# A change to a kernel

A Trainium2 kernel in Tile for eight cores. Each change is traced through the code before it is run; then its result is given, and at the end why.

## The inputs

From the reference program:

~~~python
D_MODEL = 2048
BATCH = 1
SEQ = 512
DEPTH = 1
D_MIX = D_MODEL
SSD_WIDTH = D_MIX // 2
ATT_WIDTH = D_MIX - SSD_WIDTH
SSD_HEAD_DIM = 64
SSD_HEADS = SSD_WIDTH // SSD_HEAD_DIM
SSD_GROUPS = 2
SSD_STATE = 128
SSD_CHUNK = 128
CONV_WIDTH = 4
CONV_CH = SSD_WIDTH + 2 * SSD_GROUPS * SSD_STATE
ATT_HEAD_DIM = 64
ATT_HEADS = ATT_WIDTH // ATT_HEAD_DIM
ATT_KV_HEADS = 4
ATT_GROUP = ATT_HEADS // ATT_KV_HEADS
KV_WIDTH = ATT_KV_HEADS * ATT_HEAD_DIM
CMP_BLOCK = 32
CMP_STRIDE = 16
CMP_HIDDEN = 256
SEL_BLOCK = 64
N_SELECT = 16
WINDOW = 512
Q_BLOCK = 128
N_BRANCH = 3
ROPE_THETA = 500000.0
ROPE_DIM = ATT_HEAD_DIM // 4
D_FF = -((-8 * D_MODEL) // (3 * 256)) * 256
NORM_EPS = 1e-6
NEG_INF = -1e30
FORCE_SCORE = 1e4
IN_WIDTHS = (SSD_WIDTH, CONV_CH, SSD_HEADS, ATT_WIDTH, KV_WIDTH, KV_WIDTH, KV_WIDTH, KV_WIDTH, KV_WIDTH, KV_WIDTH, ATT_HEADS * N_BRANCH)
D_IN = sum(IN_WIDTHS)
kernel_name = 'hymba_ssd_nsa_hybrid_block'
_drawn_inputs = setup_float32
def setup_float32(seed: int = 0) -> dict:
    key = jax.random.key(0)
    k = jax.random.split(key, 24)
    f32 = jnp.float32
    L = DEPTH
    def dense(kk, shape, fan_in):
        return jax.random.normal(kk, shape, f32) * fan_in ** -0.5
    def gain(kk, shape):
        return 1.0 + 0.05 * jax.random.normal(kk, shape, f32)
    dt = jnp.exp(jax.random.uniform(k[5], (L, SSD_HEADS), f32, math.log(1e-3), math.log(1e-1)))
    return {
        'x': jax.random.normal(k[0], (BATCH, SEQ, D_MODEL), f32),
        'attn_norm_w': gain(k[1], (L, D_MODEL)),
        'w_in': dense(k[2], (L, D_MODEL, D_IN), D_MODEL),
        'conv_w': dense(k[3], (L, CONV_WIDTH, CONV_CH), CONV_WIDTH),
        'conv_b': 0.01 * jax.random.normal(k[4], (L, CONV_CH), f32),
        'dt_bias': dt + jnp.log(-jnp.expm1(-dt)),
        'a_log': jnp.log(jax.random.uniform(k[6], (L, SSD_HEADS), f32, 1.0, 16.0)),
        'd_skip': 1.0 + 0.1 * jax.random.normal(k[7], (L, SSD_HEADS), f32),
        'ssd_norm_w': gain(k[8], (L, SSD_WIDTH)),
        'cmp_w1_k': dense(k[9], (L, CMP_BLOCK * ATT_HEAD_DIM, CMP_HIDDEN), CMP_BLOCK * ATT_HEAD_DIM),
        'cmp_w2_k': dense(k[10], (L, CMP_HIDDEN, ATT_HEAD_DIM), CMP_HIDDEN),
        'cmp_w1_v': dense(k[11], (L, CMP_BLOCK * ATT_HEAD_DIM, CMP_HIDDEN), CMP_BLOCK * ATT_HEAD_DIM),
        'cmp_w2_v': dense(k[12], (L, CMP_HIDDEN, ATT_HEAD_DIM), CMP_HIDDEN),
        'cmp_pe_k': 0.1 * jax.random.normal(k[13], (L, CMP_BLOCK, ATT_HEAD_DIM), f32),
        'cmp_pe_v': 0.1 * jax.random.normal(k[14], (L, CMP_BLOCK, ATT_HEAD_DIM), f32),
        'w_out': dense(k[15], (L, D_MIX, D_MODEL), D_MIX),
        'ffn_norm_w': gain(k[16], (L, D_MODEL)),
        'w_gate': dense(k[17], (L, D_MODEL, D_FF), D_MODEL),
        'w_up': dense(k[18], (L, D_MODEL, D_FF), D_MODEL),
        'w_down': dense(k[19], (L, D_FF, D_MODEL), D_FF),
        'final_norm_w': gain(k[20], (D_MODEL,)),
    }
def setup_float32(seed=0):
    import zlib
    import numpy as np
    out = dict(_drawn_inputs(seed))
    spreads = {}
    factors = {'conv_b': 6.661, 'cmp_pe_k': 33.153, 'cmp_pe_v': 3.48}
    for name, (base, spread) in spreads.items():
        noise = np.random.default_rng([zlib.crc32(name.encode()), seed]).standard_normal(out[name].shape)
        drawn = base * np.exp(spread * noise) if base else spread * noise
        out[name] = jnp.asarray(drawn.astype(out[name].dtype))
    for name, factor in factors.items():
        out[name] = (out[name] * factor).astype(out[name].dtype)
    return out
def setup_inputs():
    return {k: jnp.asarray(v).astype(jnp.bfloat16) for k, v in setup_float32(0).items()}
~~~

## The kernel

This version passes the check below. Parts that the changes do not touch are left out, as marked.

~~~python
import numpy as np
import ml_dtypes
from concourse import mybir
import concourse.bass as bass
BF = mybir.dt.bfloat16
F32 = mybir.dt.float32
ACT = mybir.ActivationFunctionType
ALU = mybir.AluOpType
AX = mybir.AxisListType
ALL = [list(range(8))]
EIGHT = ("core_a", "core_b", "hbm")
NEG = -float(2.0 ** 99)
# ... lines 13 to 26 left out
def _consts():
    bf = ml_dtypes.bfloat16
    ident = np.eye(128, dtype=np.float32)
# ... lines 30 to 46 left out
    end = np.arange(31) * 16 + 31
# ... lines 48 to 59 left out
    upper = np.where(i[:, None] <= i[None, :], 1.0, 0.0).astype(np.float32)
# ... lines 61 to 63 left out
def kernel(tc, ins, outs):
    nc = tc.nc
    V, S, G, T, SP = nc.vector, nc.scalar, nc.gpsimd, nc.tensor, nc.sync
# ... lines 67 to 69 left out
    cf_d = nc.inline_tensor(cf_np, name="cfp")
    id_d = nc.inline_tensor(id_np, name="idp")
    pid = SP.partition_id()
# ... lines 73 to 91 stand in the diff
        def weave(*gens):
            live = list(gens)
            while live:
                for x_ in list(live):
                    if next(x_, "end") == "end":
                        live.remove(x_)
        def seq(*gens):
            for x_ in gens:
                yield from x_
        def gate(tile, dep):
            V.tensor_copy(tile, dep)
        def collect(dsts, srcs, pats, key):
            with tc.collective(replica_groups=ALL, shared_outs=list(dsts), sems=len(dsts)) as cc:
                ns = [cc.remote_dma_broadcast_einops(d, s_, remote_sem=sm_, **{key: p_}) for d, s_, p_, sm_ in zip(dsts, srcs, pats, cc.sems)]
                for d, n, sm_ in zip(dsts, ns, cc.sems):
                    cc.wait_inc(sm_, n, acquire=[d])
        def ag(dst, src):
            collect([dst], [src], ["R p f -> S p R f"], "repeat")
        S.preload_act_table_set(EXPSET)
# ... lines 111 to 124 stand in the diff
            c = 0
            for st, n in parts:
                SP.dma_start(out=wt[nm][:, :, c:c + n], in_=wv[:, :, bass.ds(st, n)])
                c += n
                if nm != "ksw":
                    small()
# ... lines 131 to 133 left out
        upper = cf[:, 128:256]
        valid = cf[:, 256:257]
        mhalf = cf[:, 257:261]
        ident = idt[:]
        upad = {}
        for nm in "BCX":
            u = arp.tile([128, 515], BF, name="u" + nm, offset=125216 + 3072 + 1056 * "BCX".index(nm))
            V.memset(u[:, 0:3], 0.0)
            upad[nm] = u
        vpad = sb.tile([128, 4, 2, 2, 128], BF, name="vpad")
# ... lines 144 to 150 stand in the diff
        hidv = sb.tile([128, 2, 128], BF, name="hidv")
        kcvc = sb.tile([128, 512], BF, name="kcvc")
        ksw = sb.tile([128, 512], BF, name="ksw")
# ... lines 154 to 165 stand in the diff
        for i in range(2):
            q_ = med([128, 4, 128], BF, f"xtp{i}")
# ... lines 168 to 179 stand in the diff
        xav = xa[:].rearrange("p (t c) f -> p c t f", c=2)
        xbv = xb[:].bitcast(BF).rearrange("p (t c) f -> p c t f", c=2)
        def xTv(c, kk, ts):
            if kk < 4:
                return xav[:, c, ts, kk * 128:kk * 128 + 128]
            return xbv[:, c, ts, (kk - 4) * 128:(kk - 4) * 128 + 128]
        KO = [(c, kk) for kk in range(8) for c in range(2)]
        gate(wt["q"][0:1, 0, 0:1], payBb[0:1, 0:1])
        r0, ro = 0, {}
        cwv, cbv = ins["conv_w"][0], ins["conv_b"]
        smalls = []
        for nm, src, n in (("cwBC", cwv[:, 1024:1536].rearrange("w (s g c) -> w s g c", s=2, g=2)[:, :, bass.ds(g, 1), :].rearrange("w s o c -> w s (o c)"), 8),
                           ("cbBC", cbv[0, 1024:1536].rearrange("(s g c) -> s g c", s=2, g=2)[:, bass.ds(g, 1), :].rearrange("s o c -> s (o c)"), 2),
                           ("cwX", cwv[:, bass.ds(pid * 128, 128)], 4), ("cbX", cbv[:, bass.ds(pid * 128, 128)], 1),
                           ("pek", ins["cmp_pe_k"][0].rearrange("(t q) d -> t (q d)", q=2), 16), ("pev", ins["cmp_pe_v"][0].rearrange("(t q) d -> t (q d)", q=2), 16),
# ... lines 195 to 201 stand in the diff
            for _ in range(n):
                if smalls:
                    o_, i_ = smalls.pop(0)
                    SP.dma_start(out=o_, in_=i_)
# ... lines 206 to 208 left out
        def C(n, rows=128):
# ... lines 210 to 212 left out
        dtal = sb.tile([128, 4], BF, name="dtal")
        dskip = sb.tile([128, 1], BF, name="dskip")
        w1 = {}
        w2 = sb.tile([128, 2, 192], BF, name="w2")
        xo = sb.tile([128, 4, 256], BF, name="xo")
# ... lines 218 to 231 stand in the diff
            small()
            wload("kcvc", [(3600 + kvh * 64, 64), (3856 + kvh * 64, 64)])
            small()
            for i, s_ in enumerate("kv"):
# ... lines 236 to 244 left out
        GOFF = {("g", 0): (80160, 256), ("u", 0): (88352, 256), ("g", 256): (96544, 384), ("u", 256): (108832, 384)}
        def load_gu(lo, dep):
            for n in "gu":
                o_, w_ = GOFF[n, lo]
# ... lines 249 to 253 left out
        def load_gu5():
            wgu[5] = arp.tile([128, 16, 128], BF, name="wgu5", offset=121120)
            for i, n in enumerate(("w_gate", "w_up")):
                SP.dma_start(out=wgu[5][:, :, 64 * i:64 * i + 64], in_=ins[n][0].rearrange("(k p) c -> p k c", p=128)[:, :, 640:704])
        def rsqrt(dst, src, n, w):
            tmp = sb.tile([128, w], F32, name="rs_tmp", tag="rs_tmp", bufs=2)
# ... lines 260 to 270 stand in the diff
            S.activation(t[0:P], xh, ACT.Tanh)
            V.scalar_tensor_tensor(out=dst, in0=t[0:P], scalar=1.0, in1=xh, op0=ALU.add, op1=ALU.mult)
        def proj(nm, p, ts):
            for i, (c, kk) in enumerate(KO):
# ... lines 275 to 280 left out
        H = [dict(), dict()]
        D0 = {}
# ... lines 283 to 286 left out
        V.tensor_tensor(out=sst[:], in0=xs[:, :, 0, 256], in1=xs[:, :, 1, 256], op=ALU.add)
        rt = sb.tile([128, 4], F32, name="rt")
        rsqrt(rt[:], sst[:], 2048, 4)
        rb = rbcast(rt, 4, "x")
        V.tensor_tensor(out=ksw[:], in0=flat(pk), in1=rb[:], op=ALU.mult)
# ... lines 292 to 294 left out
        run(proj("q", pq_[:], ALLT))
        V.tensor_tensor(out=q[:], in0=flat(pq_), in1=rb[:], op=ALU.mult)
        pb_ = big([128, 2, 128], "pj_bc")
        run(proj("bc", pb_[:], bass.ds((pt_ % 2) * 2, 2)))
# ... lines 299 to 315 stand in the diff
            yield
        def g_X():
            p = big([128, 4, 128], "pj_X")
            yield from proj("X", p[:], ALLT)
            V.tensor_tensor(out=upad["X"][:, 3:515], in0=flat(p), in1=rb[:], op=ALU.mult)
            yield
        def g_z():
            p = big([128, 4, 128], "pj_z")
            yield from proj("z", p[:], ALLT)
            zh = sb.tile([128, 512], BF, name="zh", tag="xh", bufs=2)
            V.scalar_tensor_tensor(out=zh[:], in0=flat(p), scalar=0.5, in1=rb[:], op0=ALU.mult, op1=ALU.mult)
            yield
            zs = sb.tile([128, 512], BF, name="zs")
            silu(zs[:], zh[:], [128, 512])
            D0["zs"] = zs
# ... lines 331 to 345 stand in the diff
        adt = sb.tile([128, 4, 2], F32, name="adt")
        gates = sb.tile([128, 4, 6], F32, name="gates")
# ... lines 348 to 350 left out
        def dtg():
# ... lines 352 to 363 left out
            V.scalar_tensor_tensor(out=adt[:], in0=dt[:], scalar=-1.0, in1=aex[:].unsqueeze(1).broadcast_to([128, 4, 2]), op0=ALU.mult, op1=ALU.mult)
        st_prev = [None]
        def g_ssd(hf):
            c0 = 256 * hf
# ... lines 368 to 374 stand in the diff
                    T.matmul(ap[:, h, c, :], lhsT=ad[:, c, h:h + 1].broadcast_to([128, 128]), rhs=upper, start=h + c == 0, stop=False, skip_group_check=True)
            yield
            nega = sb.tile([128, 2, 2], F32, name=f"nega{hf}")
            V.tensor_scalar(out=nega[:], in0=acp[:], scalar1=-1.0, scalar2=None, op0=ALU.mult)
# ... lines 379 to 402 left out
            de = sb.tile([128, 2, 2, 128], BF, name=f"de{hf}", tag="s1k", bufs=5)
# ... lines 404 to 408 left out
            cbp = med([128, 256], F32, f"cbp{hf}")
# ... lines 410 to 413 left out
            mt = sb.tile([128, 2, 256], BF, name=f"mt{hf}", tag="s1k", bufs=5)
            cx = sb.tile([128, 2, 256], BF, name=f"cx{hf}", tag="s1k", bufs=5)
            V.tensor_tensor(out=cx[:], in0=CT.unsqueeze(1).broadcast_to([128, 2, 256]), in1=ea[:], op=ALU.mult)
            nst = 2 if hf == 0 else 1
            stp = xch([128, 2, 2, 64], F32, f"stp{hf}")
# ... lines 419 to 425 stand in the diff
                if ci == 0:
                    V.tensor_copy(st[:], stp[:, 0])
# ... lines 428 to 449 left out
        def g_pay(hf):
            c0 = 256 * hf
            ysk = H[hf]["ysk"]
            payt = sb.tile([128, 258], F32, name=f"pay{hf}", tag="pay", bufs=2)
# ... lines 454 to 467 stand in the diff
            b = sb.tile([128, 512], BF, name="rbb", tag="rbb")
            V.tensor_tensor(out=b[:], in0=keep[:], in1=C("cos"), op=ALU.mult)
            V.tensor_tensor(out=a[:], in0=p[:], in1=C("sin"), op=ALU.mult)
            for lo, hi, dst in dsts:
                V.tensor_tensor(out=dst, in0=a[lo:hi], in1=b[lo:hi], op=ALU.add)
        def g_qrope():
            p = att([128, 512], "rpq")
            T.matmul(p[:], lhsT=C("swap"), rhs=q[:], start=True, stop=True)
            yield
            rope(q, p, [(0, 128, qr[:])])
            yield
        def g_krope():
            p = att([128, 512], "rpk")
            T.matmul(p[:], lhsT=C("swap"), rhs=ksw[:], start=True, stop=True)
            yield
            rope(ksw, p, [(0, 64, kpad[0:64, 0, 0, :]), (64, 128, kpad[64:128, 1, 1, :])])
            S.copy(kpad[64:128, 1, 0, :], kpad[0:64, 0, 0, :])
            S.copy(kpad[0:64, 0, 1, :], kpad[64:128, 1, 1, :])
            yield
        def g_kcvc():
            p = big([128, 4, 128], "pj_kcvc")
            yield from proj("kcvc", p[:], ALLT)
            V.tensor_tensor(out=kcvc[:], in0=flat(p), in1=rb[:], op=ALU.mult)
            yield
        kps = {}
        def g_kp():
            for i, s_ in enumerate("kv"):
                kp = kps[s_] = sb.tile([128, 16, 32], BF, name=f"kp{s_}")
                b = 64 * i
                for par in range(2):
                    for h_ in range(2):
# ... lines 499 to 505 stand in the diff
                for t in range(16):
                    T.matmul(p[:, m, :], lhsT=w1[s_][:, t, m * 128:m * 128 + 128], rhs=kps[s_][:, t, :], start=t == 0, stop=t == 15)
                yield
            pb = sb.tile([128, 2], F32, name=f"pb{s_}")
            V.tensor_copy(pb[:], p[:, :, 31])
            hh = sb.tile([128, 2, 31], BF, name=f"hh{s_}", tag="hh", bufs=2)
            for m in range(2):
                V.tensor_scalar(out=hh[:, m, :], in0=p[:, m, 0:31], scalar1=pb[:, m:m + 1], scalar2=0.5, op0=ALU.add, op1=ALU.mult)
            th = sb.tile([128, 2, 31], BF, name=f"hth{s_}", tag="hth", bufs=2)
            S.activation(th[:], hh[:], ACT.Tanh)
            yield
            V.scalar_tensor_tensor(out=(hidk if s_ == "k" else hidv)[:, :, 0:31], in0=th[:], scalar=1.0, in1=hh[:], op0=ALU.add, op1=ALU.mult)
            p = xch([128, 64], F32, f"cp{s_}")
            for m in range(2):
                if s_ == "k":
                    T.matmul(p[:, 0:31], lhsT=w2[:, m, 0:128], rhs=hidk[:, m, :], start=m == 0, stop=m == 1)
                else:
                    T.matmul(p[:], lhsT=hidv[:, m, :], rhs=w2[:, m, 128:192], start=m == 0, stop=m == 1)
            yield
            for h in range(2):
                if s_ == "k":
                    V.tensor_copy(kcmp[64 * h:64 * h + 64, h, :], p[64 * h:64 * h + 64, 0:31])
                else:
                    V.tensor_copy(vcmp[:, h, 64 * h:64 * h + 64], p[:])
# ... lines 530 to 538 stand in the diff
                for a in range(2):
                    p = ps_[:, a, 0:nk]
                    T.matmul(p, lhsT=q[:, c0 + a * 128:c0 + a * 128 + 128], rhs=kcmp[:, h, 0:nk], start=True, stop=False)
                    c_ = (2 * hf + a) * 32
                    T.matmul(p, lhsT=ident, rhs=C("cmq")[:, c_:c_ + nk], start=False, stop=True)
# ... lines 544 to 551 stand in the diff
                T.matmul(p[:], lhsT=qr[:, c0 + qi * 128:c0 + qi * 128 + 128], rhs=kpad[:, h, b - 1, 0:n], start=True, stop=False)
# ... lines 553 to 571 stand in the diff
                V.tensor_scalar(out=P[:, 0:n], in0=P[:, 0:n], scalar1=co[:, 0:1], scalar2=gates[:, 2 * hf + qi, 3 * h + b:3 * h + b + 1], op0=ALU.mult, op1=ALU.mult)
        def at_trans(hf, h, b, qi):
            P, sm = H[hf][h, b, qi]
# ... lines 575 to 612 stand in the diff
            c0 = hf * 256
            mixAt = H[hf]["mixA"]
# ... lines 615 to 639 left out
            pay2t = sb.tile([128, 258], F32, name=f"payh{hf}", tag="pay", bufs=2)
            H[hf]["pay2t"] = pay2t
            pay2 = pay2t[:].bitcast(BF)
# ... lines 643 to 655 stand in the diff
            yield
        def g_gu(hf, js):
            D = H[hf]
# ... lines 659 to 661 left out
            for j in js:
                w = 128 if j < 5 else 64
                p = big([128, 2, 256], f"gu{hf}{j}")
                if j < 5:
                    lo = 0 if j < 2 else 256
# ... lines 667 to 717 left out
        def g_fin1(pc):
# ... lines 719 to 721 left out
            for r in range(8):
                T.matmul(p[:], lhsT=ident, rhs=rcv[:, r], start=r == 0, stop=r == 7)
            yield
            hfin = arp.tile([128, 2, 128], F32, name=f"hfin{pc}", offset=125216 + 2560)
            fsq = arp.tile([128, 2, 128], BF, name=f"fsq{pc}", offset=125216 + 4096)
# ... lines 727 to 733 stand in the diff
            p = med([128, 256], BF, f"ftp{pc}")
            for m in range(2):
                T.transpose(p[0:n, m * 128:m * 128 + 128], hfw[:, m, 0:n], ident)
            p2 = xch([128, 1], F32, f"fsp{pc}")
# ... lines 738 to 745 left out
        def g_fin2(pc):
# ... lines 747 to 752 left out
            V.tensor_scalar(out=tmp[0:n], in0=fs[0:n], scalar1=1.0 / 2048, scalar2=EPS, op0=ALU.mult, op1=ALU.add)
            rf = sb.tile([128, 1], F32, name=f"rf{pc}")
            G.tensor_tensor(out=rf[0:n], in0=tmp[0:n], in1=mhalf[0:n, 0:1], op=ALU.pow)
            fin = arp.tile([128, 8, 256], BF, name=f"fin{pc}", offset=32928 + 4096 * (pc % 2))
# ... lines 757 to 793 stand in the diff
        run(g_gu(0, range(0, 2)))
        wd = arp.tile([128, 6, 2048], BF, name="wd", offset=0)
        gate(wd[0:1, 0, 0:1], H[0]["aT"][1][0:1, 0:1])
# ... lines 797 to 818 left out
~~~

## The check

Each version is built for the chip and then run in the instruction-level simulator with its race detector on. The run must end, and the outputs must be finite and agree with the reference within bounds. A version can fail by a data race, a semaphore race, a deadlock, NaN or inf, wrong values, a read of memory that it has not written, or a refusal by the build. The simulator fills memory that was never written with NaN and refuses most reads of bytes that still belong to an earlier tile. Tile gives a tile its slot at its first write; tiles of one tag take their slots in the order in which the code first writes them, while other ready work may be reordered; a deadlock over slots is found when the kernel is built.

## Change 1, to the kernel above

~~~diff
--- before.py
+++ after.py
@@ -73,19 +73,38 @@
     g, kvh, c2, sel = pid // 4, pid // 2, pid % 2, (pid // 2) % 2
     pt_, pv = T.partition_id(), V.partition_id()
     with tc.sbuf_pool(name="ar", bufs=1) as arp, tc.sbuf_pool(name="sb", bufs=1) as sb, \
-            tc.psum_pool(name="pmm", bufs=2) as pmm, \
+            tc.psum_pool(name="pmm", bufs=3) as pmm, \
             tc.psum_pool(name="pat", bufs=3) as pat, \
-            tc.psum_pool(name="psm", bufs=2) as psm, \
+            tc.psum_pool(name="psm", bufs=1) as psm, \
             tc.psum_pool(name="pxc", bufs=1) as pxc, \
             tc.manual_schedule(engines={E.PE, E.DVE, E.Activation, E.SP}):
         def big(shape, name):
             return pmm.tile(shape, F32, name=name, tag="mm")
         def att(shape, name):
             return pat.tile(shape, F32, name=name, tag="at")
+        smb = psm.tile([128, 2, 512], BF, name="smb")
+        turn = [0]
         def med(shape, dt, name):
-            return psm.tile(shape, dt, name=name, tag="sm")
+            s_ = smb[:, turn[0]]
+            turn[0] ^= 1
+            n = int(np.prod(shape[1:]))
+            s_ = s_[:, 0:n] if dt == BF else s_.bitcast(F32)[:, 0:n]
+            if len(shape) == 3:
+                return s_.rearrange("p (a b) -> p a b", a=shape[1])
+            if len(shape) == 4:
+                return s_.rearrange("p (a b c) -> p a b c", a=shape[1], b=shape[2])
+            return s_
+        xcb = pxc.tile([128, 512], F32, name="xcb")
+        XOFF = {"stp": 0, "rbp": 0, "vec": 256, "hid": 320, "cpk": 384, "cpv": 384, "acp": 448, "ysq": 456, "hsp": 460, "fsp": 464}
         def xch(shape, dt, name):
-            return pxc.tile(shape, dt, name=name, tag="xc")
+            o_ = XOFF[name[:3]]
+            n = int(np.prod(shape[1:]))
+            s_ = xcb[:, o_:o_ + n] if dt == F32 else xcb[:, o_:o_ + n // 2].bitcast(BF)
+            if len(shape) == 3:
+                return s_.rearrange("p (a b) -> p a b", a=shape[1])
+            if len(shape) == 4:
+                return s_.rearrange("p (a b c) -> p a b c", a=shape[1], b=shape[2])
+            return s_
         def run(gen):
             for _ in gen:
                 pass
@@ -111,14 +130,14 @@
         idt = sb.tile([128, 128], BF, name="idt")
         rowsa = sb.tile([128, 128], BF, name="rowsa")
         V.memset(rowsa[:], 0.0)
-        xq = sb.tile([128, 1024], BF, name="xq")
+        xq = arp.tile([128, 1024], BF, name="xq", offset=82208)
         SP.dma_start(out=xq[:], in_=ins["x"][0][bass.ds((pid // 2) * 128, 128), bass.ds(c2 * 1024, 1024)])
         SP.dma_start(out=idt[:], in_=id_d[:, :])
         SP.dma_start(out=rowsa[0:8, :], in_=ins["attn_norm_w"][0].rearrange("(k p) -> k p", p=128)[bass.ds(c2 * 8, 8), :])
         cf = sb.tile([128, cf_np.shape[1]], F32, name="cf")
         wv = ins["w_in"][0].rearrange("(k p) c -> p k c", p=128)
         wt = {}
-        WOFF = {"ksw": (16416, 128), "q": (20512, 128), "bc": (24608, 128), "X": (28704, 128), "tok": (32800, 136), "kcvc": (37152, 128), "z": (41248, 128)}
+        WOFF = {"ksw": (16416, 128), "q": (20512, 128), "bc": (24608, 128), "X": (28704, 128), "dg": (32800, 8), "v": (33056, 128), "kcvc": (37152, 128), "z": (41248, 128)}
         for nm, (o_, w_) in WOFF.items():
             wt[nm] = arp.tile([128, 16, w_], BF, name="w_" + nm, offset=o_)
         def wload(nm, parts):
@@ -144,7 +163,7 @@
         vcmp = sb.tile([128, 2, 128], BF, name="vcmp")
         kcmp = sb.tile([128, 2, 31], BF, name="kcmp")
         kpad = sb.tile([128, 2, 2, 512], BF, name="kpad")
-        pcz = sb.tile([128, 2, 2, 128], BF, name="pcz")
+        pcz_ = [sb.tile([128, 2, 2, 128], BF, name=f"pcz{i}") for i in range(2)]
         prevp = sb.tile([128, 4, 2, 128], BF, name="prevp")
         xdtp = sb.tile([128, 2, 2, 2, 128], BF, name="xdtp")
         hidk = sb.tile([128, 2, 31], BF, name="hidk")
@@ -154,12 +173,13 @@
         hO = sb.tile([128, 2, 512], F32, name="hO")
         aT5 = sb.tile([128, 256], BF, name="aT5")
         rows = sb.tile([128, 128], BF, name="rows")
-        for t_ in (rows, vpad, kpad, hidv, pcz, vcmp, kcmp, xdtp, prevp):
+        rows1 = sb.tile([128, 128], BF, name="rows1")
+        for t_ in (rows, rows1, vpad, kpad, hidv, *pcz_, vcmp, kcmp, xdtp, prevp):
             V.memset(t_[:], 0.0)
         V.memset(aT5[64:128, :], 0.0)
         p = xch([128, 128], BF, "vecpa")
-        payA = sb.tile([128, 4, 128], BF, name="payA")
-        payB = sb.tile([128, 257], F32, name="payB")
+        payA = arp.tile([128, 4, 128], BF, name="payA", offset=84256)
+        payB = arp.tile([128, 257], F32, name="payB", offset=85280)
         payBb = payB[:].bitcast(BF)
         junk = arp.tile([128, 1024], BF, name="junk", offset=80160)
         xtp = []
@@ -168,12 +188,12 @@
             for kk in range(4):
                 T.transpose(q_[:, kk, :], xq[:, (4 * i + kk) * 128:(4 * i + kk) * 128 + 128], ident)
             xtp.append(q_)
-        T.transpose(p[:], rowsa[:], ident)
+        T.transpose(p, rowsa[:], ident)
         anwf = sb.tile([128, 8], F32, name="anwf")
         V.tensor_copy(anwf[:], p[:, 0:8])
         S.activation(junk[:], xq[:], ACT.Square, accum_out=payB[:, 256:257])
-        V.tensor_tensor(out=payA[:], in0=xtp[0][:], in1=anwf[:, 0:4].unsqueeze(2).broadcast_to([128, 4, 128]), op=ALU.mult)
-        V.tensor_tensor(out=payBb[:, 0:512].rearrange("p (k t) -> p k t", k=4), in0=xtp[1][:], in1=anwf[:, 4:8].unsqueeze(2).broadcast_to([128, 4, 128]), op=ALU.mult)
+        V.tensor_tensor(out=payA[:], in0=xtp[0], in1=anwf[:, 0:4].unsqueeze(2).broadcast_to([128, 4, 128]), op=ALU.mult)
+        V.tensor_tensor(out=payBb[:, 0:512].rearrange("p (k t) -> p k t", k=4), in0=xtp[1], in1=anwf[:, 4:8].unsqueeze(2).broadcast_to([128, 4, 128]), op=ALU.mult)
         xa = arp.tile([128, 8, 512], BF, name="xa", offset=0)
         xb = arp.tile([128, 8, 257], F32, name="xb", offset=8192)
         collect([xa[:], xb[:]], [payA[:].rearrange("p k t -> p (k t)"), payB[:]], ["R p f -> S p R f"] * 2, "repeat")
@@ -195,7 +215,9 @@
                            ("snw", ins["ssd_norm_w"][:, :], 1),
                            ("fnw", ins["ffn_norm_w"][0].rearrange("(k p) -> k p", p=128), 2),
                            ("lnw", ins["final_norm_w"].rearrange("(k p) -> k p", p=128), 2)):
-            smalls.append((rows[r0:r0 + n, :], src))
+            if nm == "pek":
+                r0 = 0
+            smalls.append(((rows1 if nm[0] == "c" else rows)[r0:r0 + n, :], src))
             ro[nm] = (r0, n)
             r0 += n
         def small(n=1):
@@ -218,14 +240,15 @@
         for i, s_ in enumerate("kv"):
             w1[s_] = arp.tile([128, 16, 256], BF, name="w1" + s_, offset=55584 + 8192 * i)
         wo = arp.tile([128, 16, 256], BF, name="wo", offset=71968)
-        smalls[:0] = [(dtal[:, 0:2], ins["dt_bias"][0:1, :].broadcast_to([128, 2])), (dtal[:, 2:4], ins["a_log"][0:1, :].broadcast_to([128, 2]))]
+        smalls[2:2] = [(dtal[:, 0:2], ins["dt_bias"][0:1, :].broadcast_to([128, 2])), (dtal[:, 2:4], ins["a_log"][0:1, :].broadcast_to([128, 2]))]
         for h in range(2):
             smalls.append((dskip[64 * h:64 * h + 64, :], ins["d_skip"][0][bass.ds(pid * 2 + h, 1)].rearrange("(a o) -> a o", o=1).broadcast_to([64, 1])))
         wload("q", [(2576 + pid * 128, 128)])
         wload("bc", [(2048 + sel * 256 + g * 128, 128)])
+        wload("dg", [(2560 + pid * 2, 2), (5136 + pid * 6, 6)])
         SP.dma_start(out=cb[:], in_=cb_d[:, :])
         small()
-        wload("tok", [(4368 + kvh * 64, 64), (4880 + kvh * 64, 64), (2560 + pid * 2, 2), (5136 + pid * 6, 6)])
+        wload("v", [(4368 + kvh * 64, 64), (4880 + kvh * 64, 64)])
         def loads2():
             gate(wt["X"][0:1, 0, 0:1], ubc[0:1, 0:1])
             wload("X", [(1024 + pid * 128, 128)])
@@ -260,11 +283,11 @@
             V.tensor_scalar(out=tmp[:], in0=src, scalar1=1.0 / n, scalar2=EPS, op0=ALU.mult, op1=ALU.add)
             G.tensor_tensor(out=dst, in0=tmp[:], in1=mhalf[:, 0:w], op=ALU.pow)
         def rbcast(r, nt, nm):
-            p = xch([128, nt * 128], F32, "rbp" + nm)
+            p = big([128, 512], "rbp" + nm) if nt == 4 else xch([128, nt * 128], F32, "rbp" + nm)
             for t in range(nt):
                 T.matmul(p[:, t * 128:t * 128 + 128], lhsT=r[:, t:t + 1].broadcast_to([128, 128]), rhs=identf, start=True, stop=True)
             b = sb.tile([128, nt * 128], F32, name="rb" + nm)
-            V.tensor_copy(b[:], p[:])
+            V.tensor_copy(b[:], p[:, 0:nt * 128])
             return b
         def silu(dst, xh, shape, P=128):
             t = sb.tile(shape, BF, name="th", tag=f"th{shape[1]}", bufs=2)
@@ -299,17 +322,50 @@
         V.tensor_tensor(out=ubc[:], in0=flat(pb_), in1=rb[:, bass.ds((pv % 2) * 256, 256)], op=ALU.mult)
         ag(landBC[:], ubc[:])
         loads2()
+        vecp = xch([128, 128], BF, "vecp1")
+        T.transpose(vecp, rows1[:], ident)
+        vec1 = sb.tile([128, 16], F32, name="vec1")
+        V.tensor_copy(vec1[:], vecp[:, 0:16])
+        bcw = vec1[:, 0:8].rearrange("p (w s) -> p s w", s=2)
+        convw = {"B": bcw[:, 0], "C": bcw[:, 1], "X": vec1[:, 10:14]}
+        hcb = sb.tile([128, 3], F32, name="hcb")
+        V.tensor_scalar(out=hcb[:, 0:2], in0=vec1[:, 8:10], scalar1=0.5, scalar2=None, op0=ALU.mult)
+        V.tensor_scalar(out=hcb[:, 2:3], in0=vec1[:, 14:15], scalar1=0.5, scalar2=None, op0=ALU.mult)
+        dgs = {}
+        for nm in "BCX":
+            dg = arp.tile([128, 4, 128], BF, name="dg" + nm, offset=125216 + 1024 * "BCX".index(nm))
+            for w in range(4):
+                if nm == "X":
+                    V.tensor_scalar(out=dg[:, w, :], in0=ident, scalar1=convw[nm][:, w:w + 1], scalar2=None, op0=ALU.mult)
+                else:
+                    S.activation(dg[:, w, :], ident, ACT.Copy, scale=convw[nm][:, w:w + 1])
+            dgs[nm] = dg
+        V_ = {}
+        def vcol(nm):
+            return V_["vec"][:, ro[nm][0]:ro[nm][0] + ro[nm][1]]
+        def g_vec():
+            vecp = xch([128, 128], BF, "vecp")
+            T.transpose(vecp, rows[:], ident)
+            V_["vec"] = sb.tile([128, 64], F32, name="vec")
+            V.tensor_copy(V_["vec"][:], vecp[:, 0:64])
+            yield
         tok = sb.tile([128, 4, 8], F32, name="tok")
-        def g_tok():
+        def g_dg():
+            p = att([128, 4, 8], "dgp")
+            for t in range(4):
+                for i, (c, kk) in enumerate(KO):
+                    T.matmul(p[:, t, :], lhsT=xTv(c, kk, t), rhs=wt["dg"][:, c * 8 + kk, :], start=i == 0, stop=i == 15)
+            V.tensor_tensor(out=tok[:], in0=p[:], in1=rt[:].unsqueeze(2).broadcast_to([128, 4, 8]), op=ALU.mult)
+            yield
+        def g_v():
             for hf in range(2):
-                p = att([128, 2, 136], f"tokp{hf}")
+                p = att([128, 2, 128], f"vp{hf}")
                 for t in range(2):
                     for i, (c, kk) in enumerate(KO):
-                        T.matmul(p[:, t, :], lhsT=xTv(c, kk, 2 * hf + t), rhs=wt["tok"][:, c * 8 + kk, :], start=i == 0, stop=i == 15)
+                        T.matmul(p[:, t, :], lhsT=xTv(c, kk, 2 * hf + t), rhs=wt["v"][:, c * 8 + kk, :], start=i == 0, stop=i == 15)
                         if i % 8 == 7:
                             yield
                 ts = slice(2 * hf, 2 * hf + 2)
-                V.tensor_tensor(out=tok[:, ts, :], in0=p[:, :, 128:136], in1=rt[:, ts].unsqueeze(2).broadcast_to([128, 2, 8]), op=ALU.mult)
                 for b in range(2):
                     V.tensor_tensor(out=vpad[:, ts, b, 0, 0:64], in0=p[:, :, 64 * b:64 + 64 * b], in1=rt[:, ts].unsqueeze(2).broadcast_to([128, 2, 64]), op=ALU.mult)
                 G.tensor_copy(vpad[:, ts, :, 1, 64:128], vpad[:, ts, :, 0, 0:64])
@@ -331,15 +387,18 @@
         def g_conv(nm):
             if nm != "X":
                 V.tensor_copy(upad[nm][:, 3:515].rearrange("p (a b) -> p a b", a=2), landBC[:, bass.ds((pv // 4) * 4 + (2 if nm == "C" else 0), 2), :])
-            p = xch([128, 512], F32, f"cv{nm}")
+            p = big([128, 512], f"cv{nm}")
             for w in range(4):
                 T.matmul(p[:], lhsT=dgs[nm][:, w, :], rhs=upad[nm][:, w:w + 512], start=w == 0, stop=w == 3)
             yield
+            hb = hcb[:, "BCX".index(nm):"BCX".index(nm) + 1]
+            th = sb.tile([128, 512], BF, name="th", tag="th512", bufs=2)
+            S.activation(th[:], p[:], ACT.Tanh, scale=0.5, bias=hb)
             xh = sb.tile([128, 512], BF, name="xh", tag="xh", bufs=2)
-            V.tensor_scalar(out=xh[:], in0=p[:], scalar1=convb[nm][:, 0:1], scalar2=0.5, op0=ALU.add, op1=ALU.mult)
+            V.tensor_scalar(out=xh[:], in0=p[:], scalar1=0.5, scalar2=hb, op0=ALU.mult, op1=ALU.add)
             yield
             c = sb.tile([128, 512], BF, name=f"c{nm}")
-            silu(c[:], xh[:], [128, 512])
+            V.scalar_tensor_tensor(out=c[:], in0=th[:], scalar=1.0, in1=xh[:], op0=ALU.add, op1=ALU.mult)
             D0["c" + nm] = c
             yield
         dt = sb.tile([128, 4, 2], F32, name="dt")
@@ -368,7 +427,7 @@
             BT, CT, XT = (D0["c" + n][:, c0:c0 + 256] for n in "BCX")
             ad, d_ = adt[:, 2 * hf:2 * hf + 2, :], dt[:, 2 * hf:2 * hf + 2, :]
             acp = xch([128, 2, 2], F32, f"acp{hf}")
-            T.matmul(acp[:], lhsT=upper, rhs=ad, start=True, stop=True)
+            T.matmul(acp, lhsT=upper, rhs=ad, start=True, stop=True)
             ap = att([128, 2, 2, 128], f"abc{hf}")
             for h in range(2):
                 for c in range(2):
@@ -419,7 +478,7 @@
             for c in range(nst):
                 T.matmul(stp[:, c], lhsT=btok[:, c, :], rhs=xdec[:, c], start=True, stop=True)
             yield
-            V.tensor_tensor(out=mt[:], in0=cbp[:].unsqueeze(1).broadcast_to([128, 2, 256]), in1=de[:].rearrange("p h c l -> p h (c l)"), op=ALU.mult)
+            V.tensor_tensor(out=mt[:], in0=cbp.unsqueeze(1).broadcast_to([128, 2, 256]), in1=de[:].rearrange("p h c l -> p h (c l)"), op=ALU.mult)
             for c in range(nst):
                 ci = 2 * hf + c
                 st = sb.tile([128, 2, 64], F32, name=f"st{ci}")
@@ -454,14 +513,14 @@
             H[hf]["payt"] = payt
             yz = sb.tile([128, 256], F32, name=f"yz{hf}", tag="s1k", bufs=5)
             V.tensor_tensor(out=yz[:], in0=ysk[:], in1=D0["zs"][:, c0:c0 + 256], op=ALU.mult)
-            S.activation(payt[:].bitcast(BF)[:, 0:256], yz[:], ACT.Copy, scale=snw[:, 0:1])
+            S.activation(payt[:].bitcast(BF)[:, 0:256], yz[:], ACT.Copy, scale=vcol("snw"))
             sq = sb.tile([128, 256], BF, name=f"sq{hf}", tag="sq")
             S.activation(sq[:], yz[:], ACT.Square)
             yield
             p = xch([128, 2], F32, f"ysq{hf}")
             for t in range(2):
                 T.matmul(p[:, t:t + 1], lhsT=sq[:, t * 128:t * 128 + 128], rhs=ones[:, 0:1], start=True, stop=True)
-            V.tensor_copy(payt[:, 256:258], p[:])
+            V.tensor_copy(payt[:, 256:258], p)
             yield
         def rope(keep, p, dsts):
             a = sb.tile([128, 512], BF, name="ra", tag="ra")
@@ -499,7 +558,7 @@
                         src = kcvc[b:b + 64, 16 * h_:16 * h_ + 496].rearrange("p (i t q) -> p q t i", t=8, q=2)[:, par]
                         (V.tensor_copy if par else S.copy)(kp[64 * par:64 * par + 64, 8 * h_:8 * h_ + 8, 0:31], src)
                 V.tensor_copy(kp[:, :, 31], vcol("pe" + s_))
-                yield
+            yield
         def g_hid(s_):
             p = xch([128, 2, 32], F32, f"hidp{s_}")
             for m in range(2):
@@ -530,9 +589,9 @@
             yield
         def at_score(hf, h, b, qi):
             c0 = 256 * hf
-            mx = sb.tile([128, 2], F32, name="mx", tag="mx", bufs=4)
-            nm = sb.tile([128, 2], F32, name="nm", tag="nm", bufs=4)
-            sm = sb.tile([128, 2], F32, name="sm", tag="sm", bufs=4)
+            mx = sb.tile([128, 2], F32, name="mx", tag="mx", bufs=6)
+            nm = sb.tile([128, 2], F32, name="nm", tag="nm", bufs=6)
+            sm = sb.tile([128, 2], F32, name="sm", tag="sm", bufs=6)
             if b == 0:
                 nk = 15 if hf == 0 else 31
                 ps_ = att([128, 2, 32], f"sc{hf}{h}")
@@ -544,8 +603,8 @@
                 V.reduce_max(mx[:], ps_[:, :, 0:nk], axis=AX.X)
                 V.tensor_scalar(out=nm[:], in0=mx[:], scalar1=-0.125, scalar2=None, op0=ALU.mult)
                 for a in range(2):
-                    S.activation(pcz[:, h, a, 0:nk], ps_[:, a, 0:nk], ACT.Exp, scale=0.125, bias=nm[:, a:a + 1], accum_out=sm[:, a:a + 1])
-                P = (pcz, nk)
+                    S.activation(pcz_[hf][:, h, a, 0:nk], ps_[:, a, 0:nk], ACT.Exp, scale=0.125, bias=nm[:, a:a + 1], accum_out=sm[:, a:a + 1])
+                P = (None, nk)
             else:
                 n = (2 * hf + qi + 1) * 128
                 p = att([128, n], f"s{hf}{h}{b}{qi}")
@@ -553,19 +612,19 @@
                 T.matmul(p[:, n - 128:n], lhsT=ident, rhs=C("mqk"), start=False, stop=True)
                 V.reduce_max(mx[:, 0:1], p[:], axis=AX.X)
                 V.tensor_scalar(out=nm[:, 0:1], in0=mx[:, 0:1], scalar1=-0.125, scalar2=None, op0=ALU.mult)
-                P = sb.tile([128, 512], BF, name="pq", tag="pq", bufs=4)
+                P = sb.tile([128, 512], BF, name="pq", tag="pq", bufs=5)
                 S.activation(P[:, 0:n], p[:], ACT.Exp, scale=0.125, bias=nm[:, 0:1], accum_out=sm[:, 0:1])
             H[hf][h, b, qi] = (P, sm)
         def at_scale(hf, h, b, qi):
             P, sm = H[hf][h, b, qi]
-            co = sb.tile([128, 2], F32, name="co", tag="co", bufs=4)
+            co = sb.tile([128, 2], F32, name="co", tag="co", bufs=6)
             if b == 0:
                 V.reciprocal(co[:], sm[:])
                 V.tensor_tensor(out=co[:], in0=co[:], in1=gates[:, 2 * hf:2 * hf + 2, 3 * h], op=ALU.mult)
                 if hf == 0:
                     V.tensor_tensor(out=co[:, 0:1], in0=co[:, 0:1], in1=valid, op=ALU.mult)
                 nk = P[1]
-                V.tensor_tensor(out=pcz[:, h, :, 0:nk], in0=pcz[:, h, :, 0:nk], in1=co[:].unsqueeze(2).broadcast_to([128, 2, nk]), op=ALU.mult)
+                V.tensor_tensor(out=pcz_[hf][:, h, :, 0:nk], in0=pcz_[hf][:, h, :, 0:nk], in1=co[:].unsqueeze(2).broadcast_to([128, 2, nk]), op=ALU.mult)
             else:
                 n = (2 * hf + qi + 1) * 128
                 V.reciprocal(co[:, 0:1], sm[:, 0:1])
@@ -575,38 +634,38 @@
             nb = 2 if b == 0 else 2 * hf + qi + 1
             tp = med([128, nb, 128], BF, f"tp{hf}{h}{b}{qi}")
             for a in range(nb):
-                T.transpose(tp[:, a, :], pcz[:, h, a, :] if b == 0 else P[:, a * 128:a * 128 + 128], ident)
+                T.transpose(tp[:, a, :], pcz_[hf][:, h, a, :] if b == 0 else P[:, a * 128:a * 128 + 128], ident)
             pT = sb.tile([128, 4, 128], BF, name="pT", tag="pT", bufs=4)
-            S.copy(pT[:, 0:nb], tp[:])
+            S.copy(pT[:, 0:nb], tp)
             H[hf][h, b, qi] = (pT, nb)
         def at_value(hf, h, b, qi, first, last):
             if first:
-                H[hf]["oT"] = big([128, 256], f"oT{hf}")
-            oT = H[hf]["oT"]
+                D0["oT"] = big([128, 2, 256], "oT")
+            oT = D0["oT"][:, hf]
             pT, nb = H[hf][h, b, qi]
             for ki in range(nb):
                 if b == 0:
                     T.matmul(oT[:, ki * 128:ki * 128 + 128], lhsT=vcmp[:, h, :], rhs=pT[:, ki, :], start=False, stop=last and ki == nb - 1, skip_group_check=True)
                 else:
                     T.matmul(oT[:, qi * 128:qi * 128 + 128], lhsT=vpad[:, ki, b - 1, h, :], rhs=pT[:, ki, :], start=first and ki == 0, stop=False, skip_group_check=True)
-        UN = [(h, b, qi) for h in range(2) for b in (1, 2) for qi in range(2)] + [(0, 0, 0), (1, 0, 0)]
-        def g_att(hf, lo=0, hi=10, hook=None):
-            n = hi - lo
-            for i in range(n + 4):
+        NC = [(h, b, qi) for h in range(2) for b in (1, 2) for qi in range(2)]
+        CM = [(0, 0, 0), (1, 0, 0)]
+        UNITS = [(0, u) for u in NC] + [(1, u) for u in NC[:8]] + [(0, u) for u in CM] + [(1, u) for u in NC[8:]] + [(1, u) for u in CM]
+        def g_att():
+            n = len(UNITS)
+            for i in range(n + 5):
+                if 3 <= i < n + 3:
+                    at_trans(UNITS[i - 3][0], *UNITS[i - 3][1])
+                if i >= 5:
+                    at_value(UNITS[i - 5][0], *UNITS[i - 5][1], i == 5, i == n + 4)
+                if 1 <= i < n + 1:
+                    at_scale(UNITS[i - 1][0], *UNITS[i - 1][1])
                 if i < n:
-                    at_score(hf, *UN[lo + i])
-                if 1 <= i < n + 1:
-                    at_scale(hf, *UN[lo + i - 1])
-                if 2 <= i < n + 2:
-                    at_trans(hf, *UN[lo + i - 2])
-                if i >= 4:
-                    if hook and lo + i - 4 == 8:
-                        yield from hook
-                    at_value(hf, *UN[lo + i - 4], lo + i - 4 == 0, lo + i - 4 == 9)
+                    at_score(UNITS[i][0], *UNITS[i][1])
                 yield
         def mixsend(hf):
             payt = H[hf]["payt"]
-            V.tensor_copy(payt[:].bitcast(BF)[:, 256:512], H[hf]["oT"][:])
+            V.tensor_copy(payt[:].bitcast(BF)[:, 256:512], D0["oT"][:, hf])
             H[hf]["mixA"] = arp.tile([128, 8, 258], F32, name=f"mixA{hf}", offset=24608 + 8256 * hf)
             ag(H[hf]["mixA"][:], payt[:])
         def g_wout(hf):
@@ -643,13 +702,13 @@
             hsq = sb.tile([128, 2, 256], BF, name=f"hsq{hf}", tag="s1k", bufs=5)
             S.activation(hsq[:], hs, ACT.Square)
             for m in range(2):
-                V.tensor_scalar(out=pay2[:, m * 256:m * 256 + 256], in0=hO[:, m, c0:c0 + 256], scalar1=fnw[:, m:m + 1], scalar2=None, op0=ALU.mult)
+                V.tensor_scalar(out=pay2[:, m * 256:m * 256 + 256], in0=hO[:, m, c0:c0 + 256], scalar1=vcol("fnw")[:, m:m + 1], scalar2=None, op0=ALU.mult)
             yield
             p = xch([128, 2], F32, f"hsp{hf}")
             for t in range(2):
                 for m in range(2):
                     T.matmul(p[:, t:t + 1], lhsT=hsq[:, m, t * 128:t * 128 + 128], rhs=ones[:, 0:1], start=m == 0, stop=m == 1)
-            V.tensor_copy(pay2t[:, 256:258], p[:])
+            V.tensor_copy(pay2t[:, 256:258], p)
             vAt = arp.tile([128, 8, 258], F32, name=f"vA{hf}", offset=41120 + 8256 * hf)
             ag(vAt[:], pay2t[:])
             H[hf]["vA"] = vAt
@@ -727,7 +786,7 @@
             hfw = arp.tile([128, 2, 128], BF, name=f"hfw{pc}", offset=125216 + 3584)
             V.tensor_tensor(out=hfin[:, :, 0:n], in0=p[:], in1=hO[:, :, t0:t0 + n], op=ALU.add)
             S.activation(fsq[:, :, 0:n], hfin[:, :, 0:n], ACT.Square)
-            V.tensor_tensor(out=hfw[:, :, 0:n], in0=hfin[:, :, 0:n], in1=lnw.unsqueeze(2).broadcast_to([128, 2, n]), op=ALU.mult)
+            V.tensor_tensor(out=hfw[:, :, 0:n], in0=hfin[:, :, 0:n], in1=vcol("lnw").unsqueeze(2).broadcast_to([128, 2, n]), op=ALU.mult)
             yield
             payt = arp.tile([128, 129], F32, name=f"payf{pc}", offset=125216 + 4608 + 544 * (pc % 2))
             pay = payt[:].bitcast(BF)
@@ -757,37 +816,27 @@
             V.tensor_scalar(out=fin[0:n], in0=fa[0:n, :, 0:256], scalar1=rf[0:n, 0:1], scalar2=None, op0=ALU.mult)
             SP.dma_start(out=out[t0:t0 + n, :], in_=fin[0:n].rearrange("p r f -> p (r f)"))
             yield
-        weave(g_tok(), seq(g_krope(), g_qrope()))
-        vecp = xch([128, 128], BF, "vecp")
-        T.transpose(vecp[:], rows[:], ident)
-        vec = sb.tile([128, 128], F32, name="vec")
-        V.tensor_copy(vec[:], vecp[:])
-        def vcol(nm):
-            return vec[:, ro[nm][0]:ro[nm][0] + ro[nm][1]]
-        bcw = vcol("cwBC").rearrange("p (w s) -> p s w", s=2)
-        convw = {"B": bcw[:, 0], "C": bcw[:, 1], "X": vcol("cwX")}
-        convb = {"B": vcol("cbBC")[:, 0:1], "C": vcol("cbBC")[:, 1:2], "X": vcol("cbX")}
-        snw, fnw, lnw = vcol("snw"), vcol("fnw"), vcol("lnw")
-        dgs = {}
-        for nm in "BCX":
-            dg = arp.tile([128, 4, 128], BF, name="dg" + nm, offset=125216 + 1024 * "BCX".index(nm))
-            for w in range(4):
-                V.tensor_scalar(out=dg[:, w, :], in0=ident, scalar1=convw[nm][:, w:w + 1], scalar2=None, op0=ALU.mult)
-            dgs[nm] = dg
+        def idle(n):
+            for _ in range(n):
+                yield
+        def take(gen, n):
+            for _ in range(n):
+                if next(gen, "end") == "end":
+                    return
+                yield
+        run(g_dg())
         dtg()
-        a0 = g_att(0, 0, 8)
-        weave(seq(g_conv("B"), g_conv("C")), (next(a0) for _ in range(3)))
-        weave(g_X(), (next(a0) for _ in range(4)))
-        s0 = seq(g_conv("X"), g_ssd(0))
-        weave(g_kcvc(), a0, (next(s0) for _ in range(5)))
-        weave(g_z(), s0, seq(g_kp(), g_hid("k")))
-        a0 = g_att(0, 8, 10)
-        weave(seq(g_hid("v"), g_pay(0)), a0)
+        weave(g_v(), seq(g_krope(), g_qrope(), g_conv("B"), g_conv("C")))
+        A = g_att()
+        M = seq(g_X(), g_kcvc(), g_z())
+        B = seq(idle(5), g_conv("X"), g_ssd(0), g_pay(0))
+        Cc = seq(idle(4), g_vec(), idle(5), g_kp(), g_hid("k"), g_hid("v"))
+        run(M); run(Cc); run(take(A, 23)); run(B)
         mixsend(0)
         load_gu(0, H[0]["payt"][:].bitcast(BF)[0:1, 256:257])
-        a1 = g_att(1)
-        weave(seq(g_ssd(1), g_pay(1)), (next(a1) for _ in range(6)))
-        weave(a1, g_wout(0))
+        B = seq(g_ssd(1), g_pay(1))
+        weave(A, take(B, 4))
+        weave(B, g_wout(0))
         load_gu(256, H[0]["pay2t"][:].bitcast(BF)[0:1, 0:1])
         load_gu5()
         mixsend(1)
~~~

### Trace

1. Hunks in order.
 - Pools: pmm goes from 2 to 3 banks, psm from 2 to 1, and pxc stays at 1. `med` hands out alternating halves of `smb`; `xch` hands out fixed word ranges of `xcb`.
 - xq, payA and payB move to arp. Weight "tok" is split into "dg" and "v".
 - pcz is doubled. rows is split into rows and rows1. xtp and p become APs.
 - Small loads are reordered, and dg loads before v.
 - rbcast with nt=4 uses `big`. vec1, hcb and dgs are built early; g_vec, g_dg and g_v are new.
 - g_conv uses `big` and fuses the bias into the Tanh.
 - Gains are read through vcol. mx/nm/sm/co get bufs 6, pq 5.
 - One oT covers both halves, with a unified attention list and a new final order.

2. Banks: pmm 3 + pat 3 + psm 1 + pxc 1 = 8, which is all eight. smb is 2·512·2 = 2048 bytes, one bank; xcb is 512·4 = 2048 bytes, one bank. An F32 `med` of 256 words fills one half exactly (cbp). A BF one of 4·128 fills 512 elements. Both fit.

3. Do xch ranges overlap? stp takes 0..256, rbp with nt=2 takes 0..256, vec 64 words at 256, hid 64 at 320, cp 64 at 384, acp 4 at 448, ysq 456..458, hsp 460..462, fsp 464. Only stp shares with rbp, and cpk with cpv. Every printed name has its three-letter key; "cv" moved to `big`.

4. Do start flags in the shared xcb break an open group? The Trainium skill's PSUM page says a first matmul clears the bits of the whole bank in the written quadrants, not the data. In g_hid the yield comes after t=15, so no group is open there. The cp loop and the hsp loop finish each pair without a yield between its matmuls. stp, acp, ysq and rbp use single-matmul groups. Finished data survives the clearing, so no printed group is cut.

5. Engines sharing one bank: PE may write one half of smb while DVE or ACT reads the other. smb and xcb are each one tensor, and Tile serializes two engines on one bank of a tensor. The same holds for the new pair in g_conv, where ACT Tanh and DVE tensor_scalar both read p. No collision follows.

6. Can a third `med` overwrite a half before it is read? xtp0 takes half 0, xtp1 half 1, and both are read before the next call. at_trans transposes and copies in one call. cbp is read after the yield that follows stp. In the first half `run(B)` has nothing interleaved. In the second, `weave(A, take(B, 4))` meets A at i=23 and 24, where `3 <= i < n + 3` (n=20, so i<23) is false: no med. After that B is woven with g_wout(0), whose body is left out.

7. The stp/rbp overlap: stp1 is written, then a yield, then read. A g_wout rbcast emitted between them would overwrite words 0..256. Four B steps are taken beforehand; the yields in the unprinted part of g_ssd are not visible. If stp's yield is the fourth, the next weave resumes B first, and the reads come ahead of g_wout. This stays a risk that the printed lines do not settle.

8. Attention list: 8 + 8 + 2 + 0 + 2 = 20 units, 25 iterations. i=5 is value of unit 0 (hf 0, b=1, qi=0, nb=1) with start, clearing the bank. Unit 1 (qi=1) writes columns 128..255 with clear bits and overwrites. Unit 8 (hf 1) starts columns 256..383 the same way. Compressed units 16 and 17 add to hf 0. `take(A, 23)` runs i=0..22, and i=22 values unit 17, so half 0 is complete before mixsend(0). i=24 values unit 19 with stop.

9. mixsend(0) reads half 0 while the bank's group is still open, with no stop given. The skill says hardware allows a synchronised read of a partial sum. PE's later writes to half 1 are ordered against this DVE read by the bank tracking. skip_group_check is set on those matmuls.

10. Slots: pq is scored at i and transposed at i+3, trans emitted before score, so four are live against 5. pT is made at i and used at i+2: three live against 4. sm is read one iteration later. pcz_[hf] is separate per half, each zeroed over all columns, so nk=15 against 31 cannot mix. oT holds one of three mm banks; conv X uses one of the other two.

11. Small loads: order is cwBC, cbBC, dt_bias, a_log, cwX, cbX, pek, pev, snw, fnw, lnw, dskip. Pops: q takes cwBC, bc takes cbBC, dg two, small() takes cwX, v takes cbX and pek. loads2 takes pev, snw, fnw, lnw and the first half of dskip in its printed lines. rows1 rows 0:8, 8:10, 10:14 and 14 match vec1's columns 0:8, 8:10, 10:14, 14. rows restarts at 0: 16+16+1+2+2 = 37 of vec's 64 columns. Everything is issued before its transpose, and dt_bias before dtg.

12. Conv values: tanh(0.5p + 0.5b), xh = 0.5p + 0.5b, c = (th+1)·xh. This equals the old silu with (p+b)·0.5. hcb columns 0, 1, 2 belong to B, C, X. The per-partition F32 operands are legal, and the th512 tag keeps its 512 columns.

13. arp bytes: dg 32800+256 = 33056, v ends at 37152 where kcvc starts. junk ends at 82208, xq at 84256, payA at 85280, payB at 86308. These lie inside g0's range 80160..88352, loaded only after mixsend(0); Tile orders the load after the earlier accesses, as for junk. sb loses about 4 KiB and gains about 2.5.

14. tok: the old columns 128:136 become dg's 0:8 in the same order (2 dt, 6 gates), scaled by rt per t. g_v keeps K at 0:64 and 64:128 per branch. g_v yields with its group open, but its bank is its own att tile. g_vec precedes g_kp in Cc; M precedes it with kcvc; zs is ready before g_pay.

15. `weave(B, g_wout(0))` also mixes the tags s1k and pay. pay has two slots: pay0 is freed after its send and the gate copy in load_gu that reads it, and pay1 and payh0 fit in either order. s1k has five, and hsq comes late in g_wout; its exact interleaving with B is in left-out lines.

16. Forecast: no printed line gives a failure. The riskiest access is stp1 against rbp in the last weave, closed if the four pre-taken B steps reach stp; next is the open-group read of oT, closed by bank ordering, the i=22 count and the skip_group_check set on those matmuls. The version is expected to pass.

Verdict before the run: it passes the check (chance of passing: 71 in 100).

### Result

The version passed the check.

## Why change 1 passed

A near version deadlocked:

~~~text
concourse.bass_interp.DeadlockException: Deadlock detected!
Tile hidpk_884 (needed by I-885, InstMatmult from kernel.py::557) is waiting for a slot of tag 'xc' of pool 'pxc' (bufs=1); all of that tag's slots are held by stp0_881.
If the tiles on a line above must be live at the same time, raise bufs= for their tag or give some of them another tag.
Core 0, ins I-886, InstMatmult from kernel.py::557 deadlocked waiting for instruction I-885, InstMatmult from kernel.py::557 to start in instruction I-886
Core 0, ins I-887, InstMatmult from kernel.py::557 deadlocked waiting for instruction I-886, InstMatmult from kernel.py::557 to start in instruction I-887
[cut]
~~~

From that version to this one (the hunks that bear on the fault; 16 others are left out):

~~~diff
--- before.py
+++ after.py
@@ -95,6 +95,15 @@
                 return s_.rearrange("p (a b c) -> p a b c", a=shape[1], b=shape[2])
             return s_
+        xcb = pxc.tile([128, 512], F32, name="xcb")
+        XOFF = {"stp": 0, "rbp": 0, "vec": 256, "hid": 320, "cpk": 384, "cpv": 384, "acp": 448, "ysq": 456, "hsp": 460, "fsp": 464}
         def xch(shape, dt, name):
-            return pxc.tile(shape, dt, name=name, tag="xc")
+            o_ = XOFF[name[:3]]
+            n = int(np.prod(shape[1:]))
+            s_ = xcb[:, o_:o_ + n] if dt == F32 else xcb[:, o_:o_ + n // 2].bitcast(BF)
+            if len(shape) == 3:
+                return s_.rearrange("p (a b) -> p a b", a=shape[1])
+            if len(shape) == 4:
+                return s_.rearrange("p (a b c) -> p a b c", a=shape[1], b=shape[2])
+            return s_
         def run(gen):
             for _ in gen:
@@ -275,9 +284,9 @@
             G.tensor_tensor(out=dst, in0=tmp[:], in1=mhalf[:, 0:w], op=ALU.pow)
         def rbcast(r, nt, nm):
-            p = xch([128, nt * 128], F32, "rbp" + nm)
+            p = big([128, 512], "rbp" + nm) if nt == 4 else xch([128, nt * 128], F32, "rbp" + nm)
             for t in range(nt):
                 T.matmul(p[:, t * 128:t * 128 + 128], lhsT=r[:, t:t + 1].broadcast_to([128, 128]), rhs=identf, start=True, stop=True)
             b = sb.tile([128, nt * 128], F32, name="rb" + nm)
-            V.tensor_copy(b[:], p[:])
+            V.tensor_copy(b[:], p[:, 0:nt * 128])
             return b
         def silu(dst, xh, shape, P=128):
@@ -379,5 +388,5 @@
             if nm != "X":
                 V.tensor_copy(upad[nm][:, 3:515].rearrange("p (a b) -> p a b", a=2), landBC[:, bass.ds((pv // 4) * 4 + (2 if nm == "C" else 0), 2), :])
-            p = xch([128, 512], F32, f"cv{nm}")
+            p = big([128, 512], f"cv{nm}")
             for w in range(4):
                 T.matmul(p[:], lhsT=dgs[nm][:, w, :], rhs=upad[nm][:, w:w + 512], start=w == 0, stop=w == 3)
@@ -823,10 +832,10 @@
         B = seq(idle(5), g_conv("X"), g_ssd(0), g_pay(0))
         Cc = seq(idle(4), g_vec(), idle(5), g_kp(), g_hid("k"), g_hid("v"))
-        weave(take(M, 30), take(A, 19), B, Cc)
+        run(M); run(Cc); run(take(A, 23)); run(B)
         mixsend(0)
         load_gu(0, H[0]["payt"][:].bitcast(BF)[0:1, 256:257])
         B = seq(g_ssd(1), g_pay(1))
-        weave(take(A, 3), take(B, 5))
-        weave(A, B, g_wout(0))
+        weave(A, take(B, 4))
+        weave(B, g_wout(0))
         load_gu(256, H[0]["pay2t"][:].bitcast(BF)[0:1, 0:1])
         load_gu5()
~~~

The easiest place to break was the single `pxc` bank. `g_ssd` writes `stp{hf}`, yields, and only then reads it with `V.tensor_copy(st[:], stp[:, 0])`; `g_hid` meanwhile wants `hidp`.

In the near version both were tiles of tag `xc`, bufs=1. Its message says `hidpk_884` waits for that slot, "held by stp0_881", and that later matmuls wait behind it. `weave(take(M, 30), take(A, 19), B, Cc)` let `Cc` emit those matmuls in the gap. The closing leg is likely that attention's DVE work, written before the `stp0` read, needs PE matmuls queued behind the blocked one; the cut message does not print it.

Here two things remove the wait. `XOFF` gives `stp` words 0 to 256 and `hid` words 320 to 384 of one `xcb`, so no slot is requested. And `run(M); run(Cc); run(take(A, 23)); run(B)` finishes `g_hid` before `g_ssd(0)` starts. No run separates the two protections.

A [128, 512] F32 tile would fill the whole bank, so `g_conv` and the nt == 4 `rbcast` moved to `big`. `stp` still shares words with the nt == 2 `rbcast`. That reuse holds through emission order, partly in left-out lines.

The trace in hindsight. The forecast was right. Steps 3 and 6 decided it: separate `xcb` ranges, and `run(B)` with nothing interleaved. The slot cycle they remove was never named.

Step 10 is false: "four are live against 5". Transpose of unit i-3 is emitted before score i, so the written order holds three `pq` tiles (i-2, i-1, i). Step 14 misnames what `g_v` keeps "at 0:64 and 64:128": the columns go to `vpad`, so they are V, not K; the column ranges are right.

Step 7 rested on unseen yields of `g_ssd`, and step 15 on the left-out lines of `g_wout`, whose body is partly printed although step 6 calls it left out; step 4 did not see `fsp`. The pass settles, for the simulator, the `stp`/`rbp` reuse and the read of `oT` before its last matmul. It settles nothing about a chip.

To carry over. When generators that hold a one-slot PSUM tile across a yield are woven, check what each in-order engine emits before that tile is read; when slots become fixed offsets, check that ranges live together are disjoint and that shared ones are read before being rewritten.
